# A change to a kernel

A Trainium2 kernel in raw Bass. Each change is traced through the code before it is run; then its result is given, and at the end why.

## The inputs

From the reference program:

~~~python
D_MODEL = 1024
BATCH = 1
SEQ = 256
DEPTH = 1
DEC_BATCH = 8
DEC_SEQ = 1
PAST_LEN = 2048
PAGE_SIZE = 128
D_CONV = D_MODEL
CONV_W = 3
D_SSM = D_MODEL
SSM_H = 16
SSM_GROUPS = D_SSM // SSM_H
STATE_N = 64
DT_MIN = 0.001
DT_MAX = 0.1
N_EXPERTS = 64
TOP_K = 8
N_ROUTE_GROUPS = 8
TOPK_GROUPS = 4
D_EXPERT = 256
D_SHARED = 256
ROUTED_SCALE = 2.5
LN_EPS = 1e-5
ALPHA = (2.0 * DEPTH) ** 0.25
BETA = (8.0 * DEPTH) ** -0.25
D_IN = 3 * D_CONV + D_SSM + 2 * D_MODEL
kernel_name = "hybrid_shortconv_s5_moe_decode_step"
F32 = jnp.float32
~~~

The reference program's inputs, by name, type and shape:

~~~text
x_prompt: float32 [1, 256, 1024]
x_sample: float32 [8, 1, 1024]
state_conv: float32 [1, 8, 2, 1024]
state_ssm_re: float32 [1, 8, 64, 64]
state_ssm_im: float32 [1, 8, 64, 64]
w_in: float32 [1, 1024, 6144]
b_in: float32 [1, 6144]
conv_w: float32 [1, 3, 1024]
w_conv_out: float32 [1, 1024, 1024]
a_re: float32 [1, 64, 64]
a_im: float32 [1, 64, 64]
log_dt: float32 [1, 64]
ssm_b_re: float32 [1, 64, 64, 16]
ssm_b_im: float32 [1, 64, 64, 16]
ssm_c_re: float32 [1, 64, 16, 64]
ssm_c_im: float32 [1, 64, 16, 64]
ssm_d: float32 [1, 1024]
w_glu: float32 [1, 1024, 1024]
b_glu: float32 [1, 1024]
w_ssm_out: float32 [1, 1024, 1024]
w_o: float32 [1, 1024, 1024]
ln1_g: float32 [1, 1024]
ln1_b: float32 [1, 1024]
w_router: float32 [1, 1024, 64]
router_bias: float32 [1, 64]
w_gate: float32 [1, 64, 1024, 256]
w_up: float32 [1, 64, 1024, 256]
w_down: float32 [1, 64, 256, 1024]
ws_gate: float32 [1, 1024, 256]
ws_up: float32 [1, 1024, 256]
ws_down: float32 [1, 256, 1024]
ln2_g: float32 [1, 1024]
ln2_b: float32 [1, 1024]
~~~

## The kernel

This version passes the check below. Parts that the changes do not touch are left out, as marked.

~~~python
from contextlib import ExitStack
import numpy as np
import concourse.bass as bass
from concourse import mybir
ALU = mybir.AluOpType
ACT = mybir.ActivationFunctionType
AX = mybir.AxisListType
F32 = mybir.dt.float32
I32 = mybir.dt.int32
BF16 = mybir.dt.bfloat16
F32R = mybir.dt.float32r
P = 128
D = 1024
KC = D // P
LP = 256
NS = 8
T = LP + NS
G, H, N = 64, 16, 64
NT = G * N // P
PB = P // 32
SEG = 64
NSEG = LP // SEG
SS = NS // NSEG
ROW = SEG + SS
HC = KC // 2
E = 64
F = 256
FC = F // P
TOPK, RG, TOPG = 8, 8, 4
EG = E // RG
ROUTED_SCALE = 2.5
EPS = 1e-5
ALPHA = 2.0 ** 0.25
TC = 3
US, CG, XC, BG, GA, GB, CONV, GLU, SSM, OUT = (i * KC for i in range(10))
STRIPS = 10 * KC
RING = 4
UNIT = 2
UNITS = NT // UNIT
TURN_AT = 6
X_FROM = CG + 4
Y_FIRST = 6
Y_AFTER = {51: (0, Y_FIRST), 55: (Y_FIRST, KC)}
GELU_AFTER = [52, 52, 53, 53, 54, 54, 55, 55]
X_PARTS = 4
V_BIN = 0
V_BGLU = V_BIN + 6 * KC
V_CW = V_BGLU + KC
V_D = V_CW + 3 * KC
V_LN = V_D + KC
V_ARE = V_LN + 4 * KC
V_AIM = V_ARE + NT
V_LDT = V_AIM + NT
V_RB = V_LDT + NT
NV = V_RB + E
EXP_C = [1.0 / 5040, 1.0 / 720, 1.0 / 120, 1.0 / 24, 1.0 / 6, 0.5, 1.0, 1.0]
LN2_HI, LN2_LO = 0.693359375, -2.12194440e-4
PI2_A, PI2_B, PI2_C = 6.28125, 1.9350051879882812e-03, 3.0199159819567e-07
MAGIC = 12582912.0
GONE = -1e30
class Steps:
    def __init__(self, eng, sem):
        self.eng, self.sem, self.n = eng, sem, 0
    def did(self, ins):
        ins.then_inc(self.sem, 1)
        self.n += 1
        return self.n
    def settle(self):
        self.eng.wait_ge(self.sem, self.n)
def build(nc, x_t, w_front, vecs, b_sm, c_sm, h0, conv_state, w_router, w_gu, w_dn,
          o_y, o_conv_p, o_conv_s, o_ssm_p, o_ssm_s):
    with ExitStack() as ctx:
        def sb(name, shape, dt=F32):
            return ctx.enter_context(nc.sbuf_tensor(name, shape, dt))
        def sem(name):
            return ctx.enter_context(nc.semaphore(name))
        def carve(flat, *shapes):
            at, out = 0, []
            for shape in shapes:
                n = int(np.prod(shape))
                names = "abcd"[:len(shape)]
                v = flat[:, at:at + n].rearrange(f"p ({' '.join(names)}) -> p {' '.join(names)}", **{m: k for m, k in zip(names, shape)})
                out.append(v)
                at += n
            assert at <= flat.shape[1], (at, flat.shape)
            return out
        SL = 64
        SLOTS = 4
        PAIRS = E // 2
        BIG = float(1 << 20)
        GU_BANK = 0
        CHUNK_BANKS = (1, 7, 2, 3, 4, 5, 1, 7)
        ADDED_FIRST = 3
        EARLY_HALVES = 4
        LATE_HALVES = 3
        LAST_PIECES = ((0, 2), (2, 4), (4, 6), (6, 8))
        BIAS_AFTER = 5
        MEAN_BANK, SQUARE_BANK = (4, 2), (5, 6)
        SHARED_BANKS = (7, 4, 5, 1)
        TOTAL_BANK = 3
        LAST_BANKS = (3, 6, 1, 7, 0, 5, 4, 3)
        vec = sb("vec", [P, NV])
        ident = sb("ident", [P, P])
        ones = sb("ones", [P, P])
        tri = sb("tri", [P, P])
        tri16 = sb("tri16", [P, P], BF16)
        ones16 = sb("ones16", [P, P], BF16)
        mu = sb("mu", [P, 3, T])
        sml = sb("sml", [P, 24, NT])
        cst = sb("cst", [P, KC, 2, NS])
        rounds = sb("rounds", [P, 2], I32)
        idx = sb("idx", [P, 2], mybir.dt.uint32)
        xT = sb("xT", [P, KC, T])
        us = sb("us", [P, KC, T])
        cgb = sb("cgb", [P, KC, T])
# ... lines 116 to 129 left out
        _, hT = carve(sml[:].rearrange("p a t -> p (a t)"), (64,), (FC, T))
        sil, wts = carve(mu[:].rearrange("p a t -> p (a t)"), (FC, T), (TC, E))
        hT_sl, h_sl, sil_sl = carve(mu[:].rearrange("p a t -> p (a t)"), (FC, 2 * SL), (F,), (F,))
        gu_ring, dn_ring, y_rest, _, gu_4 = carve(high[:], (SLOTS, KC, 2 * F), (SLOTS, FC, D), (D,), (64,), (KC, 2 * F))
        sw = nc.alloc_sbuf_tensor_at("sw", [P, 2, T], F32R, offset=high_end - 4 * (KC * 2 * F + 64 + D))
# ... lines 135 to 137 left out
        top8, cmp, before, scores_t = carve(x_rows, (TC, RG, 8), (TC, RG, RG), (RG, RG), (2 * P,))
# ... lines 139 to 142 left out
        SLOT_PAIRS = ((4, 5), (0, 1), (2, 3))
        DOWN_PAIRS = ((4, 5), (0, 1), (2, 3), (7, 5), (0, 1), (2, 3))
# ... lines 145 to 149 left out
        S, = carve(s_flat.bitcast(BF16), (2, TC, 2 * SL))
        pk, = carve(pk_flat.bitcast(BF16), (TC, E))
        wr_g = y_flat[:, D:D + KC * E].rearrange("p (k e) -> p k e", k=KC)
        HT = T - P
# ... lines 154 to 156 left out
        meta, dest, gain, row_sum, gain_sum, mean_gain, row_bias, dn_sums = carve(sml[:].rearrange("p a t -> p (a t)"), (2, 2), (2, 1), (2, 1), (2, 1), (1,), (1,), (1,), (FC, 2))
        r_, x1, sq = xcb[:], cgb[:], us[:]
        acc = x1
        POOL_SQUARES = 4
        strip_sums, weight_sum = (sml[:].rearrange("p a t -> p (a t)")[:, a:b] for a, b in ((0, KC * KC), (2 * NT, 2 * NT + KC)))
        tok = [P, P, NS]
        x_dram = nc.dram_tensor("x_rows_dram", [T, D], F32, kind="Internal").ap()
# ... lines 164 to 166 left out
        psum = ctx.enter_context(nc.psum_tensor("banks", [P, 8, 512], F32))
        X_BANKS = (psum[:, 0:2], psum[:, 2:4], psum[:, 4:6])
# ... lines 169 to 208 left out
        squared = sem("squared")
        stat_out = sem("stat_out")
        weights_summed = sem("out_weights_summed")
        mean_parts = sem("first_mean_parts_ready")
        squares_summed = sem("first_squares_summed")
        constants_ready = sem("router_constants_ready")
        eps_ready = sem("eps_ready")
        std_ready = sem("std_ready")
        x1_ready = sem("x1_ready")
        logits_ready = sem("logits_ready")
        scores_ready = sem("scores_ready")
        gained = sem("router_gained")
        bias_out = sem("router_bias_out")
        bias_ready = sem("router_bias_ready")
        logits_scaled = sem("logits_scaled")
        scores_turned = sem("scores_turned")
        x1_scaled = sem("x1_scaled")
        y_scaled = sem("y_scaled")
        router_loaded = sem("router_loaded")
        xrow_turned = sem("xrow_turned")
        xrow_ready = sem("xrow_ready")
        rows_stored = sem("rows_stored")
        picks_ready = sem("picks_ready")
        counted = sem("counted")
        lists_ready = sem("lists_ready")
        iotas_ready = sem("iotas_ready")
        gathers_cleared = sem("gathers_cleared")
        shared_gu = sem("shared_gu")
        shared_mid = sem("shared_gu_first_halves")
        shared_silu = sem("shared_silu")
        shared_h = sem("shared_h")
        shared_dn = sem("shared_dn")
        shared_used = sem("shared_used")
        gu_in = [[sem(f"gu_slot{i}_half{h}_loaded") for h in range(2)] for i in range(6)]
        dn_in = [sem(f"dn_slot{i}_loaded") for i in range(8)]
        gu_second_rows = [sem(f"last_gu{j}_second_rows_loaded") for j in range(2)]
        gu_last_rows = [sem(f"last_gu{j}_last_rows_loaded") for j in range(2)]
# ... lines 246 to 278 left out
        added = sem("added")
        y_ready = sem("y_ready")
        stored = sem("stored")
        def over_segments(table, k):
            return table[:, UNIT * k:UNIT * k + UNIT].rearrange("p (o t) s -> p o t s", o=1).broadcast_to([P, NSEG, UNIT, SEG])
        def by_segments(ap):
            return ap.rearrange("p t (g s) -> p g t s", s=SEG)
        def half_prod(k, i):
            return (prod, prod_odd)[k // 2 % 2][:, k % 2, i].rearrange("p (g t s) -> p g t s", t=UNIT, s=SEG)
        def sine_product(c, u, r):
            return prod[:, c % 2, 2 * u + r].rearrange("p (g t s) -> p g t s", t=UNIT, s=SEG)
        def prompt_part(r, k):
            return xt[:, r, :, UNIT * k:UNIT * k + UNIT, 0:SEG]
        def samples(ap):
            return ap.rearrange("p t (g i) -> p g t i", i=SS)
        def strip_count(n):
            return 16 * (n // RING + (0 if n % RING < 2 else 1))
        with nc.Block() as block:
            PER_TURN = 6
            TURNS = (PAIRS - 2) // PER_TURN
            MORE = (6, 5, 5, 6)
            MOST = TURNS + sum(MORE)
            assert 2 + PER_TURN * TURNS == PAIRS and len(MORE) == T // SL
            def n_turns(eng):
                eng.wait_ge(lists_ready, 1)
                return eng.value_load(rounds[0:1, 0:1], min_val=TURNS, max_val=MOST)
            QUARTERS = 4
            SHARED_AT = (None, (0, 1), (2,), (3,), (4,), (5,), (6, 7))
            @block.sync
            def _(sp):
                for i in range(X_PARTS):
# ... lines 310 to 312 left out
                    if i == 0:
                        sp.dma_start(vec[:], vecs).then_inc(s_vec, 16)
                for h in range(2):
                    sp.dma_start(ring[:, 1, HC * h:HC * h + HC], w_front[1, :, P * HC * h:P * HC * (h + 1)]).then_inc(second_strip[h], 16)
# ... lines 317 to 322 left out
                def load_gu(s, w, halves=range(2)):
                    for h in halves:
                        sp.dma_start(gu[s][:, HC * h:HC * h + HC], w[:, HC * 2 * F * h:HC * 2 * F * (h + 1)]).then_inc(gu_in[s][h], 16)
                parts = [("gu", 2, 0), ("dn", 2, 0), ("gu", 3, 1), ("dn", 3, 1), ("gu", 0, 4), ("dn", 4, 2), ("gu", 4, 2), ("dn", 5, 3), ("gu", E, 3), ("dn", E, 6)]
                pieces = [(kind, e, s, h) for kind, e, s in parts for h in range(2 if kind == "gu" else 1)]
                for n in range(RING, STRIPS):
                    sp.wait_ge(strips_done, n - RING + 1)
# ... lines 330 to 337 left out
                    if n == GLU + 2:
# ... lines 339 to 342 left out
                        sp.dma_start(wr, w_router).then_inc(router_loaded, 16)
                    if n > GLU + 2 and (len(pieces) > 1 or n == STRIPS - 1):
                        kind, e, s, h = pieces.pop(0)
                        if s == 4 and h == 0:
                            sp.wait_ge(ssm_stored, 16 * 2)
                        if kind == "gu":
                            load_gu(s, w_gu[e], [h])
                        else:
                            sp.dma_start(dn[s], w_dn[e]).then_inc(dn_in[s], 16)
                sp.wait_ge(strips_done, STRIPS)
# ... lines 353 to 367 left out
                def gu_rows(e, first, end):
                    return w_gu[bass.ds(e, 1), :, 2 * F * first:2 * F * end].rearrange("o p f -> (o p) f")
                def last_refill(it, slots, downs, experts):
                    for piece, (first, end) in enumerate(LAST_PIECES):
                        if piece == 0:
                            sp.wait_ge(gu_mid, it + 1)
                        if piece == 2:
                            sp.wait_ge(gu_done, it + 1)
                        for j, (s, e) in enumerate(zip(slots, experts)):
                            landed = (gu_in[s][0], gu_second_rows[j], gu_in[s][1], gu_last_rows[j])[piece]
                            sp.dma_start(gu[s][:, first:end], gu_rows(e, first, end)).then_inc(landed, 16)
                    sp.wait_ge(dn_done, it + 1)
                    for s, e in zip(downs, experts):
                        sp.dma_start(dn[s][:, 0], w_dn[bass.ds(e, 1), :, 0:D].rearrange("o p f -> (o p) f")).then_inc(dn_in[s], 16)
                    for j, (s, e) in enumerate(zip(downs, experts)):
                        sp.dma_start(dn[s][:, 1], w_dn[bass.ds(e, 1), :, D:2 * D].rearrange("o p f -> (o p) f")).then_inc(dn_last_rows[j], 16)
                def refill(it, slots, downs, experts, halves=False):
                    if halves:
                        for h, through in enumerate((gu_mid, gu_done)):
                            sp.wait_ge(through, it + 1)
                            for s, e in zip(slots, experts):
                                sp.dma_start(gu[s][:, HC * h:HC * h + HC], w_gu[bass.ds(e, 1), :, HC * 2 * F * h:HC * 2 * F * (h + 1)].rearrange("o p f -> (o p) f")).then_inc(gu_in[s][h], 16)
                    else:
                        sp.wait_ge(gu_done, it + 1)
                        for s, e in zip(slots, experts):
# ... lines 393 to 395 left out
                        if s is not None:
                            sp.dma_start(dn[s], w_dn[bass.ds(e, 1)].rearrange("o p f -> (o p) f")).then_inc(dn_in[s], 16)
                sp.wait_ge(lists_ready, 1)
                refills = sp.value_load(rounds[0:1, 1:2], min_val=TURNS - 1, max_val=MOST - 1)
                for it in range(5):
                    refill(it, SLOT_PAIRS[it % 3], DOWN_PAIRS[(it + 3) % 6] if it else (None, 5), [2 * it + 6, 2 * it + 7], halves=it < EARLY_HALVES)
                def turn_of_refills(q, last):
                    for k in range(5, 5 + PER_TURN):
                        args = (q * PER_TURN + k, SLOT_PAIRS[k % 3], DOWN_PAIRS[(k + 3) % 6], [(q * (2 * PER_TURN) + (2 * k + 6 + j)) % E for j in range(2)])
                        if last and k == 4 + PER_TURN:
                            last_refill(*args)
                        else:
                            refill(*args, halves=last and k > 3 + PER_TURN - LATE_HALVES)
                whole_turns = sp.snap(refills - 1)
                with sp.Fori(0, whole_turns) as q:
                    turn_of_refills(q, False)
                turn_of_refills(whole_turns, True)
                for h in range(KC // 2):
                    sp.wait_ge(y_ready, 2 * h + 2)
                    sp.dma_start(o_y[:, 2 * h:2 * h + 2], x1[:, 2 * h:2 * h + 2]).then_inc(stored, 16)
                sp.wait_ge(conv_stored, 16 * 3)
                sp.wait_ge(ssm_stored, 16 * 2)
                sp.wait_ge(stored, 16 * (KC // 2))
            @block.gpsimd
            def _(pool):
                st = Steps(pool, pool_own)
                st.did(pool.memset(ones[:], 1.0))
                st.did(pool.memset(ones16[:], 1.0))
                st.settle()
                pool.affine_select(out=ident[:], in_=ones[:], pattern=[[-1, P]], compare_op=ALU.is_equal,
                                   fill=0.0, base=0, channel_multiplier=1).then_inc(ident_ready, 1)
                pool.affine_select(out=tri[:], in_=ones[:], pattern=[[1, P]], compare_op=ALU.is_gt,
                                   fill=0.0, base=0, channel_multiplier=-1).then_inc(before_ready, 1)
                pool.memset(eps, EPS).then_inc(eps_ready, 1)
                pool.wait_ge(s_c, 16)
                pool.tensor_scalar(cS[:, 1], cS[:, 1], -1.0, None, ALU.mult).then_inc(negc_ready, 1)
                for k in range(UNITS):
# ... lines 433 to 440 left out
                for k in range(KC):
                    pool.tensor_scalar(wr_g[:, k], wr[:, k], vec[:, V_LN + k:V_LN + k + 1], None, ALU.mult).then_inc(gained, 1)
                pool.wait_ge(glu_ready, 1)
                pool.memset(scores_t, 0.5).then_inc(scores_cleared, 1)
# ... lines 445 to 468 left out
                def gather(u):
                    pool.sem_inc(rows_moved, 1)
                    pool.indirect_dma_start(x_rows, None, x_dram, bass.IndirectOffsetOnAxis(ap=idx[:, u:u + 1], axis=0),
                                            bounds_check=last_x, oob_is_err=False).then_inc(gathered[u], 16)
# ... lines 473 to 478 left out
                def gather_next(it, u):
                    pool.wait_ge(idx_ready, it + 3)
                    pool.wait_ge(turned, it + 2)
                    gather(u)
                with pool.Fori(0, turns) as q:
                    for k in range(PER_TURN):
                        gather_next(q * PER_TURN + k, k % 2)
                last = pool.snap(turns * (PER_TURN * KC) + 1)
                pool.wait_ge(added, last)
                chosen = pool.snap(turns * PER_TURN + 3)
                pool.wait_ge(selected, chosen)
                pool.tensor_tensor(four_sums, acc[:, 0:HC], acc[:, HC:KC], ALU.add).then_inc(channels_summed, 1)
                pool.wait_ge(channels_summed, 1)
                pool.tensor_tensor(two_sums, four_sums[:, 0:2], four_sums[:, 2:4], ALU.add).then_inc(channels_summed, 1)
                pool.wait_ge(channels_summed, 2)
                pool.tensor_tensor(channel_sum, two_sums[:, 0], two_sums[:, 1], ALU.add).then_inc(channels_summed, 1)
                for k in range(1, POOL_SQUARES):
                    pool.wait_ge(squared, KC + k + 1)
                    if k > 1:
                        pool.wait_ge(last_squares_summed, k - 1)
                    pool.tensor_tensor(sq[:, 0], sq[:, 0], sq[:, k], ALU.add).then_inc(last_squares_summed, 1)
            @block.scalar
            def _(act):
                act.wait_ge(before_ready, 1)
                act.activation(tri16[:], tri[:], ACT.Copy).then_inc(tri_ready, 1)
                act.wait_ge(angles_ready, 1)
                act.activation(sml[:, 8:10], sml[:, 8:10], ACT.Sin).then_inc(sines_ready, 1)
                act.wait_ge(s_vec, 16)
                def projected(n, out, func):
                    act.wait_ge(strips_done, n + 1)
                    act.activation(out[:, n % KC], psum[:, 6 + n % 2, 0:T], func,
                                   bias=vec[:, V_BIN + n:V_BIN + n + 1]).then_inc(bank_free[n % 2], 1)
                for n in range(US, TURN_AT):
                    projected(n, us, ACT.Identity)
                act.wait_ge(bt_turned, 1)
                for r in range(2):
                    act.activation(bT[:, r].rearrange("p (a c) s -> p a (c s)", a=2), psum[:, 2 * r:2 * r + 2, :], ACT.Copy).then_inc(bt_ready, 1)
                for n in range(TURN_AT, CG):
                    projected(n, us, ACT.Identity)
                for n in range(CG, XC):
# ... lines 519 to 528 left out
                def gelu(c):
                    act.wait_ge(y_used, c + 1)
                    act.activation(us[:, c], us[:, c], ACT.Gelu_apprx_tanh).then_inc(z_ready, 1)
# ... lines 532 to 538 left out
                for n in range(GLU, SSM):
                    act.wait_ge(strips_done, n + 1)
                    act.activation(xcb[:, n % KC], psum[:, 6 + n % 2, 0:T], ACT.Sigmoid,
                                   bias=vec[:, V_BGLU + n % KC:V_BGLU + n % KC + 1]).then_inc(bank_free[n % 2], 1)
                def squares(nth, src):
                    if nth == 0:
                        act.activation(sml[0:1, 22, 0:1], ones[0:1, 0:1], ACT.Abs_reciprocal_sqrt)
                    for n in range(KC):
                        act.wait_ge(centered, nth * KC + n + 1)
                        act.activation(sq[:, n], src[:, n], ACT.Square).then_inc(squared, 1)
                    act.wait_ge(eps_ready, 1)
                    act.wait_ge(stat_out, 2 * nth + 2)
                    act.activation(mu[:, 1], psum[:, SQUARE_BANK[nth], 0:T], ACT.Abs_reciprocal_sqrt, bias=eps, scale=1.0 / D).then_inc(std_ready, 1)
                squares(0, r_)
                act.activation(sml[0:1, 22, 0:1], ones[0:1, 0:1], ACT.Sigmoid)
# ... lines 554 to 559 left out
                for n in range(KC):
                    act.wait_ge(x1_scaled, n + 1)
                    act.activation(x1[:, n], x1[:, n], ACT.Identity, bias=vec[:, V_LN + KC + n:V_LN + KC + n + 1]).then_inc(x1_ready, 1)
                for c in range(TC):
                    act.wait_ge(xrow_turned, c + 1)
# ... lines 565 to 569 left out
                def rows_in(it):
                    act.wait_ge(turned, it)
                    act.activation(xg.rearrange("p (b k) s -> p b (k s)", b=2), psum[:, 2:4], ACT.Copy).then_inc(xg_ready, 1)
# ... lines 573 to 578 left out
                for n in range(KC):
                    act.activation(acc[:, n], x1[:, n], ACT.Copy, scale=ALPHA).then_inc(acc_ready, 1)
                def visit(it, u, first=False, last=False):
                    if last:
                        for j in range(2):
                            act.wait_ge(dn_in[DOWN_PAIRS[1][j]], turns * 32 + 16)
                            act.activation(sq[:].rearrange("p k t -> p (k t)")[:, j * D:j * D + D], dn[DOWN_PAIRS[1][j]][:, 0], ACT.Copy, accum_out=dn_sums[:, 0, j:j + 1]).then_inc(dn_summed[0], 1)
                    act.wait_ge(gu_done, it + 1)
                    if first:
                        act.wait_ge(shared_h, FC)
                    else:
                        act.wait_ge(hx_ready, it)
                    act.activation(sil_sl, psum[:, GU_BANK, 0:F], ACT.Silu).then_inc(silu_done, 1)
                    act.wait_ge(h_turned, it + 1)
                    act.activation(hT_sl.rearrange("p f s -> p (f s)"), psum[:, GU_BANK, 0:FC * 2 * SL], ACT.Copy).then_inc(hT_ready, 1)
                    if not last:
                        rows_in(it + 2)
                    else:
                        act.wait_ge(dn_last_rows[0], 16)
                        act.wait_ge(dn_summed[0], 2)
                        act.activation(sq[:].rearrange("p k t -> p (k t)")[:, 0:D], dn[DOWN_PAIRS[1][0]][:, 1], ACT.Copy, accum_out=dn_sums[:, 1, 0:1]).then_inc(dn_summed[1], 1)
                    if last:
                        act.wait_ge(gain_ready, it + 1)
                        act.activation(sml[0:1, 22, 0:1], ones[0:1, 0:1], ACT.Abs_reciprocal_sqrt)
                        act.wait_ge(row_means, 1)
                        for q in range(QUARTERS):
                            act.wait_ge(last_dn, 1 + q // 2)
                            cols = slice(D // QUARTERS * q, D // QUARTERS * (q + 1))
                            act.activation(y_rest[:, cols], psum[:, 4 + q // 2, D // QUARTERS * (q % 2):D // QUARTERS * (q % 2 + 1)], ACT.Identity,
                                           bias=row_bias, scale=gain[:, u]).then_inc(last_rows, 1)
                        return
                    act.wait_ge(dn_done, it + 1)
                    act.wait_ge(gain_ready, it + 1)
                    act.activation(y_pair[:, 0], psum[:, 4:6].rearrange("p b f -> p (b f)"), ACT.Copy, scale=gain[:, u]).then_inc(first_term, 1)
                visit(0, 0, first=True)
                with act.Fori(0, turns) as q:
                    for k in range(1, 1 + PER_TURN):
                        visit(q * PER_TURN + k, k % 2)
                visit(turns * PER_TURN + 1, 1, last=True)
                squares(1, acc)
                for n in range(KC):
                    act.wait_ge(y_scaled, n + 1)
                    act.activation(x1[:, n], x1[:, n], ACT.Identity, bias=vec[:, V_LN + 3 * KC + n:V_LN + 3 * KC + n + 1]).then_inc(y_ready, 1)
            @block.vector
            def _(dve):
                st = Steps(dve, dve_own)
                def do(ins):
                    st.did(ins)
                    st.settle()
                V = vec
                a_re, a_im, ldt = (V[:, c:c + NT] for c in (V_ARE, V_AIM, V_LDT))
                S_ = [sml[:, i] for i in range(24)]
                dt_, ard, aid, mag, lr, li, fr, fi = S_[0:8]
                sin_, cos_, t0, t1, t2, t3 = S_[8:14]
                def exp(out, x):
                    do(dve.tensor_scalar(t0, x, 1.4426950408889634, MAGIC, ALU.mult, ALU.add))
                    do(dve.tensor_scalar(t0, t0, -MAGIC, None, ALU.add))
                    do(dve.tensor_scalar(t0, t0, -126.0, 127.0, ALU.max, ALU.min))
                    do(dve.scalar_tensor_tensor(t1, t0, -LN2_HI, x, ALU.mult, ALU.add))
                    do(dve.scalar_tensor_tensor(t1, t0, -LN2_LO, t1, ALU.mult, ALU.add))
                    do(dve.tensor_scalar(t2, t1, EXP_C[0], None, ALU.mult))
                    for c in EXP_C[1:-1]:
                        do(dve.scalar_tensor_tensor(t2, t2, c, t1, ALU.add, ALU.mult))
                    do(dve.tensor_scalar(t3.bitcast(I32), t0, 127.0, 8388608.0, ALU.add, ALU.mult))
                    do(dve.scalar_tensor_tensor(out, t2, EXP_C[-1], t3, ALU.add, ALU.mult))
# ... lines 644 to 655 left out
                st.settle()
                dve.sem_inc(angles_ready, 1)
                exp(mag, ard)
                dve.wait_ge(sines_ready, 1)
# ... lines 660 to 674 left out
                def wide(v, m):
                    return v.rearrange("p (t o) -> p t o", o=1).broadcast_to([P, NT, m])
# ... lines 677 to 690 left out
                while m < SEG:
# ... lines 692 to 705 left out
                    do(dve.tensor_scalar(ws, t2, 2.0, None, ALU.mult))
                    vc, vs, wc, ws = wc, ws, (S_[16] if wc is S_[14] else S_[14]), (S_[17] if ws is S_[15] else S_[15])
                    m *= 2
                carry_re, carry_im = S_[20], S_[21]
# ... lines 710 to 770 left out
                def turned_forward(k):
                    ct, sn = over_segments(cosT, k), over_segments(sinT, k)
                    g_re, g_im = prompt_part(0, k), prompt_part(1, k)
                    c = UNIT * k // PB
                    u = k % (PB // UNIT)
                    st.did(dve.tensor_tensor(sine_product(c, u, 0), g_im, sn, ALU.mult))
                    do(dve.tensor_tensor(sine_product(c, u, 1), g_re, sn, ALU.mult))
                    st.did(dve.tensor_tensor(g_re, g_re, ct, ALU.mult))
                    do(dve.tensor_tensor(g_im, g_im, ct, ALU.mult))
                    dve.tensor_tensor(g_re, g_re, sine_product(c, u, 0), ALU.subtract)
                    dve.tensor_tensor(g_im, g_im, sine_product(c, u, 1), ALU.add).then_inc(rot_done, 1)
                def skip_added(c):
                    dve.wait_ge(y_ready_ssm, c + 1)
                    y = psum[:, c % Y_FIRST, 0:T].rearrange("p (g s) -> p g s", s=ROW)
                    u_p = us[:, c, 0:LP].rearrange("p (g s) -> p g s", s=SEG)
                    u_s = us[:, c, LP:T].rearrange("p (g i) -> p g i", i=SS)
                    skip = V[:, V_D + c:V_D + c + 1]
                    dve.scalar_tensor_tensor(u_p, u_p, skip, y[:, :, 0:SEG], ALU.mult, ALU.add)
                    dve.scalar_tensor_tensor(u_s, u_s, skip, y[:, :, SEG:ROW], ALU.mult, ALU.add).then_inc(y_used, 1)
# ... lines 790 to 795 left out
                    def cw(k, n):
                        return V[:, V_CW + k * KC + n:V_CW + k * KC + n + 1]
# ... lines 798 to 831 left out
                def sum_weights(n):
                    dve.wait_ge(slot_loaded[n % RING], strip_count(n))
                    dve.tensor_reduce(strip_sums.rearrange("p (n k) -> p n k", n=KC)[:, n - OUT], ring[:, n % RING], AX.X, ALU.add).then_inc(weights_summed, 1)
                def sum_inputs(first, end):
                    for k in range(first, end):
                        do(dve.scalar_tensor_tensor(mu[:, 2], bgb[:, k], weight_sum[:, k:k + 1], mu[:, 2], ALU.mult, ALU.add))
                def residual(n):
                    dve.wait_ge(strips_done, n + 1)
                    dve.scalar_tensor_tensor(xcb[:, n % KC], xT[:, n % KC], ALPHA, psum[:, 6 + n % 2, 0:T], ALU.mult, ALU.add).then_inc(bank_free[n % 2], 1)
# ... lines 841 to 864 left out
                def center(nth, src, n):
                    dve.wait_ge(stat_out, 2 * nth + 1)
                    dve.scalar_tensor_tensor(src[:, n], psum[:, MEAN_BANK[nth], 0:T], -1.0 / D, src[:, n], ALU.mult, ALU.add).then_inc(centered, 1)
                def deviation(nth):
                    dve.wait_ge(centered, KC * (nth + 1))
                    dve.wait_ge(std_ready, nth + 1)
                    do(dve.scalar_tensor_tensor(mu[:, 2], psum[:, SQUARE_BANK[nth], 0:T], D * EPS, mu[:, 1], ALU.add, ALU.mult))
                    do(dve.scalar_tensor_tensor(mu[:, 2], mu[:, 2], -0.5 / D, mu[:, 1], ALU.mult, ALU.mult))
                    do(dve.scalar_tensor_tensor(mu[:, 0], mu[:, 2], 1.5, mu[:, 1], ALU.add, ALU.mult))
# ... lines 874 to 880 left out
                dve.wait_ge(strips_done, STRIPS)
                dve.scalar_tensor_tensor(r_[:, KC - 1], mu[:, 1], -1.0 / D, psum[:, 6 + (STRIPS - 1) % 2, 0:T], ALU.mult, ALU.add).then_inc(centered, 1)
                dve.wait_ge(centered, KC)
                dve.sem_inc(bank_free[(STRIPS - 1) % 2], 1)
                deviation(0)
                dve.wait_ge(logits_ready, 1)
                for half, tokens in enumerate((slice(0, HT), slice(P, T))):
                    rows = slice(E * half, E * half + E)
                    dve.tensor_tensor(logits_t[rows], psum[rows, 0, 0:HT], mu[rows, 0, tokens], ALU.mult).then_inc(logits_scaled, 1)
                for n in range(KC):
                    dve.scalar_tensor_tensor(x1[:, n], r_[:, n], vec[:, V_LN + n:V_LN + n + 1], mu[:, 0], ALU.mult, ALU.mult).then_inc(x1_scaled, 1)
                dve.wait_ge(scores_turned, 1)
                rb = vec[:, V_RB:V_RB + E].rearrange("p (o e) -> p o e", o=1).broadcast_to([P, TC, E])
# ... lines 894 to 929 left out
                def select(u, pair, nth):
                    p2 = pos[:, :, bass.ds(pair * 2, 2)]
                    dve.tensor_tensor(S[:, u].rearrange("p c (j s) -> p c j s", j=2),
                                      iota[:, u].rearrange("p (c j s) -> p c j s", c=1, j=1).broadcast_to([P, TC, 2, SL]),
                                      p2.rearrange("p c (j s) -> p c j s", s=1).broadcast_to([P, TC, 2, SL]), ALU.is_equal).then_inc(select_ready, 1)
                    dve.wait_ge(select_ready, nth)
                    dve.tensor_scalar(p2, p2, -float(SL), None, ALU.add).then_inc(shifted, 1)
                def number(u, base):
                    dve.wait_ge(dve_idx, base + 2)
                    dve.tensor_scalar(dest[:, u], meta[:, u, 1:2], 0.0, BIG, ALU.is_equal, ALU.mult).then_inc(dve_idx, 1)
                    dve.wait_ge(dve_idx, base + 3)
                    dve.scalar_tensor_tensor(idx[:, u:u + 1], meta[:, u, 1:2], -1.0, dest[:, u], ALU.add, ALU.add).then_inc(idx_ready, 1)
                def indices(u, base):
                    for j in range(2):
                        h = slice(SL * j, SL * j + SL)
                        dve.tensor_reduce(meta[h, u], psum[h, 6, 6 * j:6 * j + 6].rearrange("p (q v) -> p q v", q=2), AX.X, ALU.add).then_inc(dve_idx, 1)
                    number(u, base)
# ... lines 947 to 961 left out
                do(dve.tensor_scalar(rounds[:, 1:2], cm, 1.0, float(TURNS - 1), ALU.mult, ALU.add))
                dve.sem_inc(lists_ready, 1)
                do(dve.tensor_reduce(total, wts, AX.X, ALU.add))
                do(dve.reciprocal(total, total))
# ... lines 966 to 970 left out
                do(dve.tensor_copy(val[:, :, :, 0, 2], wts))
                dve.sem_inc(weights_ready, 1)
                for u in range(2):
                    dve.wait_ge(weights_out, u + 1)
# ... lines 975 to 985 left out
                def add(n, first, bank):
                    dve.wait_ge(combined, first + (n + 1))
                    dve.tensor_tensor(acc[:, n], acc[:, n], psum[:, bank, 0:T], ALU.add).then_inc(added, 1)
                def sum_last_rows(j):
                    dve.wait_ge(dn_last_rows[j], 16)
                    dve.tensor_reduce(dn_sums[:, 1, j:j + 1], dn[DOWN_PAIRS[1][j]][:, 1], AX.X, ALU.add).then_inc(dn_summed[1], 1)
                def visit(it, u, before=None, last=False):
                    if last:
                        dve.wait_ge(dn_done, it)
                        dve.tensor_reduce(row_sum[:, 0], psum[:, 4:6].rearrange("p b f -> p (b f)"), AX.X, ALU.add).then_inc(rows_read, 1)
                    dve.wait_ge(idx_ready, it + 1)
                    dve.tensor_scalar(sw_last if last else sw[:, u], token_no, meta[:, u, 1:2], None, ALU.is_equal).then_inc(sw_ready, 1)
                    dve.tensor_copy(gain[:, u], meta[:, u, 0:1]).then_inc(gain_ready, 1)
                    if not last:
                        dve.wait_ge(selected, it + 1)
                        dve.wait_ge(shifted, it + 2)
                        select(u, (it + 2) % PAIRS, it + 3)
                    if last:
                        dve.wait_ge(channels_summed, 1)
                    if before is not None:
                        dve.wait_ge(added, before + 1)
                        for n in range(KC if last else ADDED_FIRST):
                            add(n, before, CHUNK_BANKS[n])
                    if last:
                        dve.wait_ge(channels_summed, 3)
                        dve.wait_ge(rows_read, 1)
                        do(dve.tensor_tensor(gain_sum, row_sum[:, 0], gain[:, 1 - u], ALU.mult))
                        dve.scalar_tensor_tensor(both_sums, sw[:, 1 - u], gain_sum, channel_sum, ALU.mult, ALU.add).then_inc(rows_summed, 1)
                        dve.wait_ge(gain_ready, it + 1)
                        do(dve.tensor_scalar(mean_gain, gain[:, u], -1.0 / D, None, ALU.mult))
                    dve.wait_ge(silu_done, it + 1)
                    dve.tensor_tensor(h_sl, sil_sl, psum[:, GU_BANK, F:2 * F], ALU.mult).then_inc(hx_ready, 1)
                    if before is not None and not last:
                        for n in range(ADDED_FIRST, KC):
                            add(n, before, CHUNK_BANKS[n])
                    if not last:
                        dve.wait_ge(selected, it + 3)
                        dve.wait_ge(turned, it + 1)
                        dve.wait_ge(sw_ready, it + 1)
                        dve.wait_ge(gain_ready, it + 1)
                        indices(u, it * 3 + 6)
                    if last:
                        sum_last_rows(1)
                        return
                    dve.wait_ge(first_term, it + 1)
                    dve.scalar_tensor_tensor(y_pair[:, 1], psum[:, 4:6].rearrange("p b f -> p (b f)"), gain[:, u], y_pair[:, 0], ALU.mult, ALU.subtract).then_inc(y_split, 1)
                visit(0, 0)
                dve.wait_ge(acc_ready, KC)
                dve.sem_inc(added, 1)
                with dve.Fori(0, turns) as q:
                    for k in range(1, 1 + PER_TURN):
                        visit(q * PER_TURN + k, k % 2, before=q * (PER_TURN * KC) + KC * (k - 1))
                visit(turns * PER_TURN + 1, 1, before=turns * (PER_TURN * KC), last=True)
                last = dve.snap(turns * (PER_TURN * KC) + KC)
                dve.wait_ge(added, last + 1)
                dve.wait_ge(stat_out, 3)
                for n in range(KC):
                    dve.scalar_tensor_tensor(acc[:, n], psum[:, MEAN_BANK[1], 0:T], -1.0 / D, acc[:, n], ALU.mult, ALU.add).then_inc(sum_centered, 1)
                    if n == BIAS_AFTER:
                        dve.wait_ge(rows_summed_last, 1)
                        dve.tensor_tensor(row_bias, psum[:, GU_BANK, 0:1], mean_gain, ALU.mult).then_inc(row_means, 1)
                for n in range(KC):
                    dve.wait_ge(sum_centered, n + 1)
                    dve.wait_ge(combined, last + (n + 1))
                    dve.tensor_tensor(acc[:, n], acc[:, n], psum[:, LAST_BANKS[n], 0:T], ALU.add).then_inc(centered, 1)
                deviation(1)
                for n in range(KC):
                    dve.scalar_tensor_tensor(x1[:, n], acc[:, n], vec[:, V_LN + 2 * KC + n:V_LN + 2 * KC + n + 1], mu[:, 0], ALU.mult, ALU.mult).then_inc(y_scaled, 1)
            @block.tensor
            def _(pe):
                def strip(n, rhs, rhs_ready=None, between=None):
                    if n >= 2:
                        pe.wait_ge(slot_loaded[n % RING], strip_count(n))
                        pe.wait_ge(bank_free[n % 2], n // 2)
                    for k in range(KC):
                        if rhs_ready is not None:
                            pe.wait_ge(rhs_ready, k + 1)
                        if n == 0 and k % (KC // X_PARTS) == 0:
                            pe.wait_ge(x_in[k // (KC // X_PARTS)], 16 * 2)
                        if n == 1 and k % HC == 0:
                            pe.wait_ge(second_strip[k // HC], 16)
                        ins = pe.matmul(psum[:, 6 + n % 2, 0:T], ring[:, n % RING, k], rhs[:, k], start=(k == 0), stop=(k == KC - 1))
                        if k == KC - 1:
                            ins.then_inc(strips_done, 1)
                        if between is not None:
                            between(k)
                def state_inputs(c, r):
                    nth = 4 * c + 2 * r
                    if r == 0:
                        pe.wait_ge(bank_free[c % 2], c // 2 + 1)
                    if nth > 1:
                        pe.wait_ge(bx_used, nth - 1)
                    for i in range(PB):
                        rows = slice(32 * i, 32 * i + 32)
                        ins = pe.matmul(X_BANKS[(nth + i // UNIT) % 3][:, i % UNIT, 0:T], bT[rows, r, c, :], us[rows, c, :], start=True, stop=True)
                        if i % UNIT == UNIT - 1:
                            ins.then_inc(bx_ready, 1)
                def outputs(c):
                    pe.wait_ge(rot_done, PB // UNIT * (c + 1))
                    if c >= Y_FIRST:
                        pe.wait_ge(y_used, c - Y_FIRST + 1)
                    y = psum[:, c % Y_FIRST, 0:T]
                    for r in range(2):
                        for i in range(PB):
                            ins = pe.matmul(y[32 * i:32 * i + 32], cS[:, r, PB * c + i], xt[:, r, :, PB * c + i], start=(r == 0), stop=(r == 1))
                    ins.then_inc(y_ready_ssm, 1)
                def keep_warm(n, bank):
                    for _ in range(n):
                        pe.matmul(psum[:, bank, 0:P], ident[:], ident[:], start=True, stop=True)
# ... lines 1095 to 1105 left out
                for n in range(CG, GLU):
                    def inputs_between(k, n=n):
                        if k % HC == HC - 1:
                            state_inputs(n - X_FROM, k // HC)
                    if n == X_FROM:
                        pe.wait_ge(bt_ready, 2)
                    if n == CONV:
                        pe.wait_ge(v_ready, 1)
                    strip(n, xT if n < CONV else xcb, between=inputs_between if X_FROM <= n < X_FROM + KC else None)
                    if n in Y_AFTER:
                        pe.wait_ge(negc_ready, 1)
                        for c in range(*Y_AFTER[n]):
                            outputs(c)
                for n in range(GLU, SSM):
                    strip(n, us, rhs_ready=z_ready if n == GLU else None)
                for n in range(SSM, OUT):
                    strip(n, cgb, rhs_ready=glu_ready if n == SSM else None)
                for n in range(OUT, STRIPS):
                    if n == STRIPS - 1:
                        pe.wait_ge(mean_parts, 1)
                        pe.matmul(psum[:, MEAN_BANK[0], 0:T], ones[:], mu[:, 2], start=True, stop=True).then_inc(stat_out, 1)
                    strip(n, bgb, rhs_ready=m_ready if n == OUT else None)
                def logits(first, end):
                    for k in range(first, end):
                        pe.wait_ge(centered, k + 1)
                        for half, tokens in enumerate((slice(0, HT), slice(P, T))):
                            ins = pe.matmul(psum[E * half:E * half + E, 0, 0:HT], wr_g[:, k], r_[:, k, tokens], start=(k == 0), stop=(k == KC - 1))
                    return ins
# ... lines 1134 to 1141 left out
                for k in range(KC):
                    for half in range(2):
                        ins = pe.matmul(psum[E * half:E * half + E, 1, 0:1], wr[:, k], vec[:, V_LN + KC + k:V_LN + KC + k + 1], start=(k == 0), stop=(k == KC - 1))
                ins.then_inc(bias_out, 1)
                def turn_scores():
                    pe.wait_ge(scores_ready, 1)
                    for c, (half, at) in enumerate(((0, 0), (1, 0), (1, P))):
                        rows = slice(E * half, E * half + E)
                        ins = pe.transpose(scores_in[:, c], scores_t[rows, at:at + P], ident[rows, rows])
                    ins.then_inc(scores_turned, 1)
                def shared_in(f, first, end):
                    for k in range(first, end):
                        ins = pe.matmul(psum[:, SHARED_BANKS[f], 0:T], gu[3][:, k, f * P:f * P + P], x1[:, k], start=(k == 0), stop=(k == KC - 1))
                    if end == KC:
                        ins.then_inc(shared_gu, 1)
                    return ins
                def turn_x1(c, k):
                    return pe.transpose(psum[0:tok[c], 2 * (c % 2) + k // 4, (k % 4) * P:(k % 4) * P + P], x1[:, k, c * P:c * P + tok[c]], ident[:])
# ... lines 1160 to 1182 left out
                def select_part(u, q, out):
                    for c in range(TC):
                        ins = pe.matmul(psum[:, 6, 0:6], S[:, u, c], val[:, c, u * 2:u * 2 + 2, q], start=(c == 0), stop=(c == TC - 1))
                    ins.then_inc(out, 1)
                def select(u, pair):
                    for c in range(TC):
                        ins = pe.matmul(psum[:, 6, 0:12], S[:, u, c], val[:, c, bass.ds(pair * 2, 2)].rearrange("p e q v -> p (e q v)"), start=(c == 0), stop=(c == TC - 1))
                    ins.then_inc(selected, 1)
                def turn():
                    for k in range(KC):
                        ins = pe.transpose(psum[:, 2 + k // 4, (k % 4) * P:(k % 4) * P + P], x_rows[:, k * P:k * P + P], ident[:])
                    ins.then_inc(turned, 1)
# ... lines 1195 to 1213 left out
                def combine_chunk(n, u, bank, shared=False):
                    for term in range(2):
                        ins = pe.matmul(psum[:, bank, 0:T], y_pair[:, term, n * P:n * P + P], sw[:, u], start=(term == 0 and not shared), stop=(term == 1))
                    ins.then_inc(combined, 1)
                def shared_down(n, bank):
                    for f in range(FC):
                        ins = pe.matmul(psum[:, bank, 0:T], dn[6][:, f, n * P:n * P + P], hT[:, f], start=(f == 0), stop=False)
                    return ins
                def combine(u, first, shared, rows_summed_first=False):
                    for n in range(KC):
                        if rows_summed_first and CHUNK_BANKS[n] in (4, 5):
                            pe.wait_ge(rows_read, 1)
                        if CHUNK_BANKS[n] in CHUNK_BANKS[:n]:
                            pe.wait_ge(added, first + (CHUNK_BANKS.index(CHUNK_BANKS[n]) + 2))
                        if n in shared:
                            pe.wait_ge(dn_in[6], 16)
                            shared_down(n, CHUNK_BANKS[n])
                        combine_chunk(n, u, CHUNK_BANKS[n], shared=(n in shared))
                def banks_added(first, *banks):
                    last = max(n for n in range(KC) if CHUNK_BANKS[n] in banks)
                    pe.wait_ge(added, first + (last + 2))
                def visit(it, u, slots, downs, loaded, halves, first_down=None, before=None, gathers=None, shared=(), by_halves=True):
# ... lines 1236 to 1279 left out
                    for j in range(2):
                        pe.wait_ge(dn_in[downs[j]], loaded if downs[j] != 4 and downs[j] != 7 else first_down)
                    pe.wait_ge(hT_ready, it + 1)
                    if before is not None:
                        banks_added(before, 4, 5)
                    def down(h, f):
                        for j in range(2):
                            ins = pe.matmul(psum[SL * j:SL * j + SL, 4 + h, :], hT_sl[:, f, SL * j:SL * j + SL],
                                            dn[downs[j]][:, f, h * 512:h * 512 + 512], start=(f == 0), stop=(f == FC - 1))
                        return ins
# ... lines 1290 to 1307 left out
                def turn_of_pairs(q, shared=False, last=False):
                    for k in range(1, 1 + PER_TURN):
                        visit(q * PER_TURN + k, k % 2, SLOT_PAIRS[k % 3], DOWN_PAIRS[k % 6], q * 32 + (16 * (k // 3) + 16), 1 + k // 3 + (last and k > PER_TURN - LATE_HALVES), q * 16 + (16 if k == 3 else 32),
                              before=q * (PER_TURN * KC) + KC * (k - 1), gathers=q * 48 + 16 * ((k + 1) // 2 + 1), shared=SHARED_AT[k] if shared else (), by_halves=last and k > PER_TURN - LATE_HALVES)
# ... lines 1312 to 1323 left out
                for n in range(KC):
                    pe.wait_ge(last_rows, QUARTERS if LAST_BANKS[n] in (4, 5) else 1 + n // 2)
                    if LAST_BANKS[n] in LAST_BANKS[:n]:
                        pe.wait_ge(centered, KC + LAST_BANKS.index(LAST_BANKS[n]) + 1)
# ... lines 1328 to 1333 left out
def kernel(x_prompt, x_sample, state_conv, state_ssm_re, state_ssm_im,
# ... lines 1335 to 1340 left out
    def a(x):
        return np.asarray(x)
    def chunks(v):
        return np.moveaxis(a(v).reshape(v.shape[:-1] + (KC, P)), -1, 0)
    def strips(w):
        return a(w).reshape(KC, P, -1, P).transpose(2, 1, 0, 3)
    def by_state(v):
        v = a(v).reshape(v.shape[:-2] + (NT, P))
        return np.moveaxis(v, -1, 0)
# ... lines 1350 to 1370 left out
    def experts_in(g, u, n):
        w = np.concatenate([a(g).reshape(n, KC, P, F), a(u).reshape(n, KC, P, F)], axis=3)
        return w.transpose(0, 2, 1, 3).reshape(n, P, KC * 2 * F)
    def experts_out(w, n):
        return a(w).reshape(n, FC, P, D).transpose(0, 2, 1, 3).reshape(n, P, FC * D)
# ... lines 1376 to 1390 left out
    for name in arrays:
        arrays[name] = np.ascontiguousarray(arrays[name])
        args[name] = nc.dram_tensor(name, arrays[name].shape, F32, kind="ExternalInput").ap()
    for name, shape in outs.items():
        args[name] = nc.dram_tensor(name, shape, F32, kind="ExternalOutput").ap()
# ... lines 1396 to 1406 left out
~~~

## The check

Each version is built for the chip and then run in the instruction-level simulator with its race detector on. The run must end, and the outputs must be finite and agree with the reference within bounds. A version can fail by a data race, a semaphore race, a deadlock, NaN or inf, wrong values, a read of memory that it has not written, or a refusal by the build. The simulator fills memory that was never written with NaN and refuses most reads of bytes that still belong to an earlier tile.

## Change 1, to the kernel above

~~~diff
--- before.py
+++ after.py
@@ -94,6 +94,7 @@
         EARLY_HALVES = 4
         LATE_HALVES = 3
         LAST_PIECES = ((0, 2), (2, 4), (4, 6), (6, 8))
+        POOL_SCALED = (7, 6)
         BIAS_AFTER = 5
         MEAN_BANK, SQUARE_BANK = (4, 2), (5, 6)
         SHARED_BANKS = (7, 4, 5, 1)
@@ -224,6 +225,9 @@
         scores_turned = sem("scores_turned")
         x1_scaled = sem("x1_scaled")
         y_scaled = sem("y_scaled")
+        y_divided = sem("y_divided")
+        last_deviation = sem("last_deviation")
+        y_finished = sem("y_finished")
         router_loaded = sem("router_loaded")
         xrow_turned = sem("xrow_turned")
         xrow_ready = sem("xrow_ready")
@@ -411,7 +415,10 @@
                     turn_of_refills(q, False)
                 turn_of_refills(whole_turns, True)
                 for h in range(KC // 2):
-                    sp.wait_ge(y_ready, 2 * h + 2)
+                    if 2 * h in POOL_SCALED:
+                        sp.wait_ge(y_finished, len(POOL_SCALED))
+                    else:
+                        sp.wait_ge(y_ready, 2 * h + 2)
                     sp.dma_start(o_y[:, 2 * h:2 * h + 2], x1[:, 2 * h:2 * h + 2]).then_inc(stored, 16)
                 sp.wait_ge(conv_stored, 16 * 3)
                 sp.wait_ge(ssm_stored, 16 * 2)
@@ -497,6 +504,9 @@
                     if k > 1:
                         pool.wait_ge(last_squares_summed, k - 1)
                     pool.tensor_tensor(sq[:, 0], sq[:, 0], sq[:, k], ALU.add).then_inc(last_squares_summed, 1)
+                pool.wait_ge(last_deviation, 1)
+                for n in POOL_SCALED:
+                    pool.tensor_tensor(x1[:, n], acc[:, n], mu[:, 0], ALU.mult).then_inc(y_divided, 1)
             @block.scalar
             def _(act):
                 act.wait_ge(before_ready, 1)
@@ -616,7 +626,7 @@
                         visit(q * PER_TURN + k, k % 2)
                 visit(turns * PER_TURN + 1, 1, last=True)
                 squares(1, acc)
-                for n in range(KC):
+                for n in range(KC - len(POOL_SCALED)):
                     act.wait_ge(y_scaled, n + 1)
                     act.activation(x1[:, n], x1[:, n], ACT.Identity, bias=vec[:, V_LN + 3 * KC + n:V_LN + 3 * KC + n + 1]).then_inc(y_ready, 1)
             @block.vector
@@ -1049,8 +1059,12 @@
                     dve.wait_ge(combined, last + (n + 1))
                     dve.tensor_tensor(acc[:, n], acc[:, n], psum[:, LAST_BANKS[n], 0:T], ALU.add).then_inc(centered, 1)
                 deviation(1)
-                for n in range(KC):
+                dve.sem_inc(last_deviation, 1)
+                for n in range(KC - len(POOL_SCALED)):
                     dve.scalar_tensor_tensor(x1[:, n], acc[:, n], vec[:, V_LN + 2 * KC + n:V_LN + 2 * KC + n + 1], mu[:, 0], ALU.mult, ALU.mult).then_inc(y_scaled, 1)
+                for i, n in enumerate(POOL_SCALED):
+                    dve.wait_ge(y_divided, i + 1)
+                    dve.tensor_scalar(x1[:, n], x1[:, n], vec[:, V_LN + 2 * KC + n:V_LN + 2 * KC + n + 1], vec[:, V_LN + 3 * KC + n:V_LN + 3 * KC + n + 1], ALU.mult, ALU.add).then_inc(y_finished, 1)
             @block.tensor
             def _(pe):
                 def strip(n, rhs, rhs_ready=None, between=None):
~~~

### Trace

1. The hunks, in order.
 - `POOL_SCALED = (7, 6)`: a Python constant naming two chunks of the last layer norm.
 - Three new semaphores: `y_divided`, `last_deviation`, `y_finished`.
 - Sync engine: the store for h = 3 (2h = 6) waits `y_finished` ≥ 2; the other three still wait `y_ready` ≥ 2h+2.
 - GpSimd: after its last `sq` sum, waits `last_deviation` ≥ 1, then two `tensor_tensor` multiplies, `acc[:, n] * mu[:, 0]` into `x1[:, n]`, n = 7 then 6, each incrementing `y_divided`.
 - ScalarE: the final bias loop runs n = 0..5.
 - VectorE: `sem_inc(last_deviation, 1)` after `deviation(1)`; scaling loop n = 0..5; then a `tensor_scalar` for n = 7, 6 in place on `x1`, incrementing `y_finished`.

2. Aliasing first. `r_, x1, sq = xcb[:], cgb[:], us[:]` and `acc = x1`. So `acc[:, n]` and `x1[:, n]` are the same bytes, and the GpSimd multiply is in place: `x1[:,7] = x1[:,7] * mu[:,0]`. Input and output have identical access patterns, [128, 264] fp32. Elementwise with exact overlap, each element is read before its result is written. The same engine already does `sq[:, 0] = sq[:, 0] + sq[:, k]`. Operands are all SBUF, so the rule that GpSimd cannot touch PSUM is met.

3. Does `last_deviation` cover the write of `mu[:, 0]`? `deviation` ends with `do(dve.scalar_tensor_tensor(mu[:, 0], ...))`. `do` is `st.did(ins)` then `st.settle()`, which waits on `dve_own` reaching `st.n`. The increment rides on the instruction itself, so it marks completion. The `dve.sem_inc(last_deviation, 1)` follows that wait in the queue, so it fires only once `mu[:, 0]` has landed. The Trainium skill's PSUM page warns that a sequencer increment does not signal completion of prior engine work; here the preceding wait supplies the completion. The passing code uses the form in `st.settle()` then `dve.sem_inc(angles_ready, 1)`.

4. Does it also cover the last write of `acc[:, 7]` and `acc[:, 6]`? Those come from the `centered` loop: `acc[:, n] + psum[LAST_BANKS[n]]` with `.then_inc(centered, 1)`. `deviation(1)` starts with `dve.wait_ge(centered, KC * (nth + 1))` = 16. The increments number 8 from the first norm and 8 from the second, so 16 means every chunk is written. This wait precedes the `sem_inc` on the same queue. The GpSimd read is therefore ordered after all eight writes.

5. Other readers of `acc[:, 6]` and `acc[:, 7]`: ScalarE's `squares(1, acc)` reads `src[:, n]` into `sq[:, n]`, with `squared` incremented. GpSimd now overwrites these chunks. Is the ScalarE read finished? `deviation(1)` waits `std_ready` ≥ 2. The ScalarE instruction incrementing it waits `stat_out` ≥ 4, which comes from a PE matmul over the sums of squares. That PE text is left out, but the matmul needs every square to give a right mean, and before the change VectorE overwrote the same chunks in place behind this same `deviation`. The new path adds one semaphore to that chain: ScalarE square → PE → ScalarE `std_ready` → VectorE → GpSimd. An additional direct link exists for k = 1..3 only, `squared` ≥ 12. For chunks 6 and 7 the order passes through PE's wait on `squared`.

6. Could GpSimd still be writing when VectorE reads? For i = 0, n = 7, VectorE waits `y_divided` ≥ 1; for i = 1, n = 6, it waits ≥ 2. Does a value of 1 uniquely mean n = 7? The two multiplies are on one queue without a wait between them. The Trainium skill's GPSIMD page says the eight cores may run ahead individually, but an instruction completes only when all eight are done, and each core takes instructions in order. Core k finishes its share of the first before its share of the second, so the first completes no later than the second. Both increments come from one engine in FIFO order, as with `squared`, which is counted this way. The wait for 1 is sound.

7. The two GpSimd multiplies touch distinct chunks and only share the read of `mu[:, 0]`, so no dependency needs a wait between them. Is `mu[:, 0]` overwritten later? `deviation(1)` is its last writer. Its later VectorE uses are reads.

8. Before this, the GpSimd loop for `sq` ends at k = 3. Does it involve `x1`? `sq` is `us`, distinct from `cgb`. The last add's completion is awaited by someone else through `last_squares_summed`; the new multiplies do not read it. The wait for `last_deviation` needs `stat_out` ≥ 4, which needs those sums; they are issued earlier on GpSimd, so no cycle arises.

9. VectorE `tensor_scalar` operands: two `[P, 1]` columns of `vec`, both fp32, the same dtype rule met. Columns: V_LN+2KC+n is the gain and V_LN+3KC+n the bias, as ScalarE uses `V_LN + 3 * KC + n` for the bias. Max index V_LN+31 < V_LN+4KC = V_ARE. Result: `(acc * mu0) * g + b`, equal to `(acc * g) * mu0 + b` up to fp32 rounding. `mu[:, 0]` carries the reciprocal deviation, used as the multiplier in both orders. VectorE in a 2-port mode against GpSimd contends only for time.

10. Loop counts. `y_scaled` gets 6 increments; ScalarE waits 1..6 and gives 6 `y_ready`. Sync waits 2, 4, 6 for h = 0, 1, 2. For h = 3, `2 * h in POOL_SCALED` is 6 in (7, 6), true, and `y_finished` ≥ 2 covers chunks 6 and 7. The two VectorE ops finish in order and both are counted. `stored` still totals 16·4 = 64. Were chunks 6 and 7 stored otherwise? Only at h = 3, `x1[:, 6:8]`.

11. Deadlock test: VectorE waits on `y_divided`, GpSimd on `last_deviation`, whose increment precedes it on VectorE. The six scalings lie between, none waiting on GpSimd. Three extra semaphores: hardware has 256 on the core, of which some are reserved. The printed declarations plus loops (`gu_in` 12, `dn_in` 8) show no sum exceeding what is left, though the full list is partly left out and a total cannot be formed. No SBUF is added.

12. Weighing: the riskiest new access is GpSimd's in-place overwrite of `acc[:, 6:8]`, closed by `deviation(1)`'s waits on `centered` ≥ 16 and `std_ready` ≥ 2 ahead of `last_deviation`. The return hand-off is closed by `dve.wait_ge(y_divided, i + 1)`, and the store by `y_finished` ≥ 2. A remaining doubt is the semaphore total, which cannot be summed. The forecast is a pass.

Verdict before the run: it passes the check (chance of passing: 90 in 100).

### Result

The version passed the check. It also gave the right result on a Trainium2 chip.

## Why change 1 passed

A near version failed with a semaphore race:

~~~text
SemaphoreRace: SP (I-801) waits for semaphore $247 y_ready >= 2, which can be met by Activation (I-1381) (incremented it to 1), DVE (I-2924) (incremented it to 2) and also by DVE (I-2924) (incremented it to 2), DVE (I-2926) (incremented it to 5): on hardware the wait may pass after either.
~~~

From that version to this one:

~~~diff
--- before.py
+++ after.py
@@ -228,4 +228,5 @@
         y_divided = sem("y_divided")
         last_deviation = sem("last_deviation")
+        y_finished = sem("y_finished")
         router_loaded = sem("router_loaded")
         xrow_turned = sem("xrow_turned")
@@ -415,5 +416,8 @@
                 turn_of_refills(whole_turns, True)
                 for h in range(KC // 2):
-                    sp.wait_ge(y_ready, 2 * h + 2)
+                    if 2 * h in POOL_SCALED:
+                        sp.wait_ge(y_finished, len(POOL_SCALED))
+                    else:
+                        sp.wait_ge(y_ready, 2 * h + 2)
                     sp.dma_start(o_y[:, 2 * h:2 * h + 2], x1[:, 2 * h:2 * h + 2]).then_inc(stored, 16)
                 sp.wait_ge(conv_stored, 16 * 3)
@@ -1061,5 +1065,5 @@
                 for i, n in enumerate(POOL_SCALED):
                     dve.wait_ge(y_divided, i + 1)
-                    dve.tensor_scalar(x1[:, n], x1[:, n], vec[:, V_LN + 2 * KC + n:V_LN + 2 * KC + n + 1], vec[:, V_LN + 3 * KC + n:V_LN + 3 * KC + n + 1], ALU.mult, ALU.add).then_inc(y_ready, 1)
+                    dve.tensor_scalar(x1[:, n], x1[:, n], vec[:, V_LN + 2 * KC + n:V_LN + 2 * KC + n + 1], vec[:, V_LN + 3 * KC + n:V_LN + 3 * KC + n + 1], ALU.mult, ALU.add).then_inc(y_finished, 1)
             @block.tensor
             def _(pe):
~~~

The easiest place to break was the hand-off to the output stores, since chunks 6 and 7 are now finished by VectorE while ScalarE finishes 0 to 5. In the near version VectorE's last line ended in `.then_inc(y_ready, 1)`, so two engines raised one semaphore. The message shows `y_ready >= 2` being met with one Activation increment and one by DVE (I-2924), or with both DVE increments among those counted. The value 2 therefore did not prove that ScalarE had finished chunks 0 and 1, which the store for h = 0 reads.

Here the line ends in `.then_inc(y_finished, 1)`. `y_ready` is raised by ScalarE alone, six times in n order, so 2, 4 and 6 mean chunks 0-1, 2-3 and 4-5. The store for h = 3 waits `y_finished` for `len(POOL_SCALED)`, that is 2, both VectorE increments.

The rule, from the message: a counted wait races with an increment that it did not count when that increment can stand in for one that it counted and is ordered neither after the wait nor after the increments that the wait counted. The data side is held by `dve.sem_inc(last_deviation, 1)` behind `deviation(1)`, whose last `do` settles `mu[:, 0]`, and by `dve.wait_ge(y_divided, i + 1)`.

The trace in hindsight. Step 10 decided it: six `y_ready` increments from ScalarE for waits 2, 4, 6, and a separate `y_finished` for h = 3. It did not name the mixed-engine hazard as the risk; step 12 put the in-place overwrite first.

Step 5 says "An additional direct link exists for k = 1..3 only, `squared` ≥ 12". The wait is `KC + k + 1`, so 10, 11, 12; the 12 is right for k = 3 alone. The order for chunks 6 and 7 rests there on left-out PE lines. Step 11's semaphore total could not be formed; the build settles it. Step 8 speaks of the last add being awaited "by someone else", in lines left out.

To carry over. When part of a loop's work moves to another engine, check, for each wait on a counted semaphore it fed, that every increment the wait does not count is ordered after the wait or after the increments it counts, or give the moved part its own semaphore and recount every wait.
